# A change to a kernel

A Trainium2 kernel in Tile. Each change is traced through the code before it is run; then its result is given, and at the end why.

## The inputs

From the reference program:

~~~python
D_MODEL = 1024
BATCH = 1
SEQ = 256
DEPTH = 2
DEC_BATCH = 8
DEC_SEQ = 1
PAST_LEN = 2048
PAGE_SIZE = 128
N_MIXERS = 2
N_RWKV = (DEPTH + 1) // 2
N_RET = DEPTH // 2
RW_HEAD = 64
RW_HEADS = D_MODEL // RW_HEAD
RW_DECAY_LORA = 64
RW_AAA_LORA = 64
RW_GATE_LORA = 128
RW_GN_EPS = 64e-5
RET_HEADS = 4
RET_DK = D_MODEL // RET_HEADS
RET_DV = 2 * RET_DK
RET_CHUNK = 128
RET_GN_EPS = 1e-6
ROPE_BASE = 10000.0
D_FF = 2816
FFN_RES = 0.5
RMS_EPS = 1e-6
kernel_name = 'rwkv7_retnet_macaron_hybrid_step'
RWKV_KEYS = ('rw_mu', 'rw_w0', 'rw_w1', 'rw_w2', 'rw_a0', 'rw_a1', 'rw_a2', 'rw_g1', 'rw_g2',
             'rw_kk', 'rw_ka', 'rw_rk', 'rw_wr', 'rw_wk', 'rw_wv', 'rw_wo', 'rw_lnx_g', 'rw_lnx_b')
RET_KEYS = ('ret_wq', 'ret_wk', 'ret_wv', 'ret_wg', 'ret_wo')
~~~

The reference program's inputs, by name, type and shape:

~~~text
x_prompt: float32 [1, 256, 1024]
x_sample: float32 [8, 1, 1024]
state_rwkv_shift: float32 [1, 8, 1024]
state_rwkv_wkv: float32 [1, 8, 16, 64, 64]
state_ret: float32 [1, 8, 4, 256, 512]
ln_ffn1: float32 [2, 1024]
ff1_wg: float32 [2, 1024, 2816]
ff1_wu: float32 [2, 1024, 2816]
ff1_wd: float32 [2, 2816, 1024]
ln_mix: float32 [2, 1024]
ln_ffn2: float32 [2, 1024]
ff2_wg: float32 [2, 1024, 2816]
ff2_wu: float32 [2, 1024, 2816]
ff2_wd: float32 [2, 2816, 1024]
ln_final: float32 [1024]
rw_mu: float32 [1, 6, 1024]
rw_w0: float32 [1, 1024]
rw_w1: float32 [1, 1024, 64]
rw_w2: float32 [1, 64, 1024]
rw_a0: float32 [1, 1024]
rw_a1: float32 [1, 1024, 64]
rw_a2: float32 [1, 64, 1024]
rw_g1: float32 [1, 1024, 128]
rw_g2: float32 [1, 128, 1024]
rw_kk: float32 [1, 1024]
rw_ka: float32 [1, 1024]
rw_rk: float32 [1, 16, 64]
rw_wr: float32 [1, 1024, 1024]
rw_wk: float32 [1, 1024, 1024]
rw_wv: float32 [1, 1024, 1024]
rw_wo: float32 [1, 1024, 1024]
rw_lnx_g: float32 [1, 1024]
rw_lnx_b: float32 [1, 1024]
ret_wq: float32 [1, 1024, 1024]
ret_wk: float32 [1, 1024, 1024]
ret_wv: float32 [1, 1024, 2048]
ret_wg: float32 [1, 1024, 2048]
ret_wo: float32 [1, 2048, 1024]
~~~

## The kernel

This version passes the check below. Parts that the changes do not touch are left out, as marked.

~~~python
from contextlib import ExitStack
import numpy as np
import concourse.bacc as bacc
import concourse.bass as bass
import concourse.tile as tile
from concourse import mybir
from concourse.bass_utils import run_bass_kernel_spmd
F32 = mybir.dt.float32
F32R = mybir.dt.float32r
AF = mybir.ActivationFunctionType
ALU = mybir.AluOpType
AX = mybir.AxisListType
PSUM = bass.MemoryType.PSUM
D, T, NP, NS = 1024, 264, 256, 8
KT = D // 128
# ... lines 16 to 32 left out
class Step:
    def __init__(self, ctx, nc, tc, io):
# ... lines 35 to 49 left out
        self.a_p = e(tc.tile_pool(name="a", bufs=18))
# ... lines 51 to 71 left out
    def act(self, out, in_, func=AF.Copy, scale=1.0, bias=None):
        kw = {} if bias is None else dict(bias=bias)
        ins = self.nc.scalar.activation(out=out, in_=in_, func=func, scale=scale, **kw)
        table = TABLES.get(func, self.table)
        if table != self.table:
            self.tc.keep_in_program_order(ins)
        us = 0.05 + 0.000836 * cols(out) + 0.042 * (out.dtype == F32R) + 1.3 * (table != self.table)
        us += 0.093 * (isinstance(scale, bass.AP) + (bias is not None))
        self.spent("act", us, out, in_, scale)
        self.table = table
        return ins
# ... lines 83 to 85 left out
    def tt(self, out, a, b, op=ALU.mult):
        ins = self.nc.vector.tensor_tensor(out=out, in0=a, in1=b, op=op)
        self.pin(ins)
        self.spent("dve", 0.07 + 0.00104 * cols(out), out, a, b)
    def pool_tt(self, out, a, b, op=ALU.mult):
        self.nc.gpsimd.tensor_tensor(out=out, in0=a, in1=b, op=op)
        self.spent("pool", 0.15 + 0.0021 * cols(out), out, a, b)
    def stt(self, out, a, s, b, op0=ALU.mult, op1=ALU.mult):
        ins = self.nc.vector.scalar_tensor_tensor(out=out, in0=a, scalar=s, in1=b, op0=op0, op1=op1)
        self.pin(ins)
        self.spent("dve", 0.07 + 0.00104 * cols(out) + 0.06 * isinstance(s, bass.AP), out, a, b, s)
    def ts(self, out, a, s1, s2=None, op0=ALU.mult, op1=None):
# ... lines 98 to 109 left out
    def mm(self, out, lhsT, rhs, start=True, stop=True, behind=False):
        ins = self.nc.tensor.matmul(out=out, lhsT=lhsT, rhs=rhs, start=start, stop=stop)
        if behind:
            self.tc.keep_in_program_order(ins)
        m, n = cols(lhsT), cols(rhs) / 2400
        if rhs.dtype == F32R:
            us = n + 0.003
        elif m > 64:
            us = max(4 * n, 0.215)
        elif n > 0.2:
            us = 1.1 * n
        else:
            us = max(4 * n * 0.66, 0.09) if m > 32 and not behind else 0.035
        self.spent("pe", us, out, lhsT, rhs)
# ... lines 124 to 145 left out
    def wt(self, key, k, m, whole=False):
# ... lines 147 to 165 left out
    def weave(self, main, sides=()):
        self.sides, self.rank = list(sides), {}
        at = {}
# ... lines 169 to 259 left out
        self.one = cp.tile([128, 1], F32, name="one")
# ... lines 261 to 281 left out
    def ffn_steps(self, l, which, gain, tail):
        wg, wu, wd = (f"ff{which}_{n}.{l}" for n in ("wg", "wu", "wd"))
        xg = self.xg
        with self.tc.tile_pool(name=f"h{which}{l}", bufs=1) as hp:
# ... lines 286 to 293 left out
            def out(m):
                G, U = acc.pop((wg, m)), acc.pop((wu, m))
# ... lines 296 to 307 left out
            n0 = 3 if first else 2
# ... lines 309 to 314 left out
            for m in range(n0):
                out(m)
            for m in range(n0, FT):
# ... lines 318 to 321 left out
            for m in range(KT):
# ... lines 323 to 326 left out
                z = hp.tile([128, T], F32, tag="z", name="z", bufs=2)
                self.stt(z, ps, 0.5, rs)
                self.tt(self.x[:, m, :], z, self.x[:, m, :], ALU.add)
                self.feed(m, gain, tail)
    def final(self):
# ... lines 332 to 335 left out
        for f in (0, 6, 1, 7, 2, 3, 4, 5):
            (self.pool_tt if f >= 6 else self.tt)(self.xf[:, f, :], self.xf[:, f, :], rs)
# ... lines 338 to 349 left out
def pack_w(inp, order):
    U = -(-len(order) // UT)
    W = np.zeros((U * UT, 128, 128), np.float32)
    cache = {}
    for i, (key, k, m) in enumerate(order):
# ... lines 355 to 358 left out
def pack_par(inp):
# ... lines 360 to 363 left out
    cols += [inp["rw_" + n][0].reshape(-1) for n in ("w0", "a0", "kk", "ka", "rk", "lnx_g", "lnx_b")]
    return np.ascontiguousarray(np.concatenate([c.reshape(KT, 128) for c in cols], 0).T)
EXPMH = float(np.exp(-0.5))
class Rwkv(Step):
    def rw_consts(self, p):
# ... lines 369 to 371 left out
        self.ident = c[:, CST["ident"]:CST["ident"] + 128]
# ... lines 373 to 375 left out
        self.m_ak, self.m_up = col("m_ak", 64), col("m_up", 64)
        self.m_kq = col("m_ak", 128)
        self.eye2 = col("eye2", 64)
# ... lines 379 to 384 left out
    def rwkv(self, gain):
        nc, tc, ps_, late = self.nc, self.tc, self.ps, self.late
# ... lines 387 to 389 left out
        NC = NP // 64
        r4 = lambda t: t[:, 0:NP].rearrange("p (c t) -> p c t", c=NC)
        with ExitStack() as ctx:
            e = ctx.enter_context
            P1 = e(tc.tile_pool(name="rw1", bufs=1))
            P = e(tc.tile_pool(name="rw", bufs=2))
            self.rw_consts(P1)
            def slot(name, n=T, dt=F32, tag="m", bufs=None):
                return P.tile([128, SLOT], dt, tag=tag, name=name, bufs=bufs or NM)[:, 0:n]
            same = dict(vT="mx", yl="lw", z2="kkn", z0="ta")
            def tmp(name, n=T, bufs=2):
                tag = same.get(name, name)
                return P.tile([128, n if tag in ("bs", "mv", "sd4", "nm4") else SLOT], F32, tag=tag, name=name, bufs=bufs)[:, 0:n]
            def parts(x, where="mm"):
                h, l = (slot("part", T, F32R) if w == "m" else
                        self.a_p.tile([128, T + NS], F32R, tag="a", name="part")[:, 0:T] for w in where)
                self.act(h, x)
                self.tt(l, x, h, ALU.subtract)
                return h, l
            sh, xt = self.sh, self.xt
            hv = P1.tile([128, 4, KT], F32, name="hv")
            for i, k in enumerate(("w0", "a0", "ka")):
                self.ts(hv[:, i, :], v(k), 0.5)
# ... lines 413 to 419 stand in the diff
            for p0 in (32, 96):
                nc.gpsimd.memset(X[p0:p0 + 32, :, 0:32], 0.0)
            own = lambda e: slice(64 * e, 64 * e + 64)
            oth = lambda e: slice(64 - 64 * e, 128 - 64 * e)
            wide = lambda name: P.tile([128, 512], F32, tag="w", name=name, bufs=NW)
            def scaled(key, cols):
                ws = [self.wt(key, k, 0) for k in range(KT)]
                r2 = self.raw_p.tile([128, UT, 128], F32, tag="raw", name="raw2")
                for c0, c1, mu in cols:
                    m = v(f"mu.{mu}").unsqueeze(2).to_broadcast([128, KT, c1 - c0])
                    self.tt(r2[:, :, c0:c1], self.raw[:, :, c0:c1], m)
                h2, l2 = self.split(r2)
                return ws, [(h2[:, k, :], l2[:, k, :]) for k in range(KT)]
            acc, hid, mix, go = [], [], {}, {}
            hz = [slot("hz", T + 1) for f in range(KT)]
            xx = [slot("xx") for f in range(KT)]
# ... lines 436 to 442 stand in the diff
            flat = lambda t: t.rearrange("p f b -> p (f b)")
            st = [{} for f in range(KT)]
            rnr = [None, None]
            mark = self.mark
            def stream():
                loras = [scaled("wa1", ((0, 64, 1), (64, 128, 4))), scaled("rw_g1", ((0, 128, 5),))]
                acc.extend((ps_(), ps_()) for _ in loras)
                rs = None
                for k0, k1 in ((0, TU["RK"]), (TU["RK"], KT)):
                    for (W0, W2), (Y0, Y2) in zip(loras, acc):
                        for k in range(k0, k1):
                            self.mm3(Y0[:, 0:T], W0[k], xg[k], k == 0, k == KT - 1)
                            self.mm3(Y2[:, 0:T + NS], W2[k], xt[k], k == 0, k == KT - 1)
                            yield
                    if rs is None:
                        rs = self.rms()
                        for f in range(KT):
                            nc.gpsimd.memset(hz[f][:, 0:1], 0.0)
                            self.stt(hz[f][:, 1:T + 1], self.x[:, f, :], par("ln_mix.0", f), rs)
# ... lines 462 to 472 left out
                for g in range(2):
                    kp = [ps_()[:, 0:T] for _ in range(4)]
# ... lines 475 to 481 left out
                def vs(f):
                    p = ps_()[:, 0:T]
# ... lines 484 to 489 left out
                def rs_(f):
                    p = ps_()[:, 0:T]
# ... lines 492 to 494 left out
                    st[f]["rc"] = slot("rc")
                    self.act(st[f]["rc"], p)
                    self.act(dq[:, 4, f, :], p[:, NP:T])
                    mark(f"r{f}")
                    self.beside(TU["prep"], prep(f))
                for i in range(KT + TU["IL"]):
# ... lines 501 to 504 left out
                    if i >= TU["IL"]:
                        yield from vs(i - TU["IL"])
                g2.extend(self.wt("rw_g2", 0, f) for f in range(KT))
                po = {}
                def wo(m, k):
                    if k == 0:
                        po[m] = ps_()[:, 0:T]
                    self.mm3(po[m], self.wt("rw_wo", k, m), go[k], k == 0, k == KT - 1)
                n0, n1 = TU["n0"], TU["n1"]
                for k in range(KT - 1):
                    yield f"go{k}"
                    for m in range(n0):
                        wo(m, k)
                        yield
                for m in range(n0, n1):
                    for k in range(KT - 1):
                        wo(m, k)
                        yield
                yield f"go{KT - 1}"
                for m in range(KT):
                    for k in range(KT - 1 if m < n1 else 0, KT):
                        wo(m, k)
                        yield
# ... lines 528 to 537 stand in the diff
                for p in range(KT // 2):
                    self.beside(TU["head"] + TU["headf"] * p, heads2(p))
                self.beside(TU["decode"], decode())
            def mixes(name, mu):
                if TU["wait_" + name]:
                    yield TU["wait_" + name]
# ... lines 544 to 552 left out
            def prod(p, name, k, m):
                w = self.wt("rw_w" + name, k, m, name in WHOLE)
                if name in WHOLE:
                    self.mm(p, w, mix[name, k], k == 0, k == KT - 1)
                else:
                    self.mm3(p, w, mix[name, k], k == 0, k == KT - 1)
            def hidden(rs):
                for i, (Y0, Y2) in enumerate(acc):
                    z2 = tmp("z2", T + 1)
                    z0 = tmp("z0", T)
# ... lines 563 to 566 left out
                    self.tt(z0[:, 0:NP], z0[:, 0:NP], z2[:, 0:NP], ALU.add)
                    self.tt(z0[:, NP:T], z0[:, NP:T], Y2[:, T:T + NS], ALU.add)
                    if i == 0:
                        self.act(z0[0:64, :], z0[0:64, :], AF.Tanh)
                    else:
                        self.act(z0, z0, AF.Tanh, scale=0.5)
                        self.ts(z0, z0, 0.5, 0.5, ALU.mult, ALU.add)
                    hid.append(parts(z0, "aa" if i else "mm"))
                mark("hid")
                yield
            def gather(q, f, src):
                nc.gpsimd.tensor_copy(dq[:, q, f, :], src)
            def each(fn):
                for c in range(NC):
                    for e0 in EH:
                        fn(slice(e0, e0 + 64), c)
            def quarter(p):
                return p.rearrange("p (c s) -> p c s", c=NC)
            def k_out(g, kp):
                sqs = []
                for j in range(4):
                    f = 4 * g + j
                    st[f]["k"] = slot("k")
                    self.act(st[f]["k"], kp[j])
                    sq = self.a_p.tile([128, T + NS], F32, tag="a", name="sq")[:, 0:T]
# ... lines 592 to 596 left out
            def lengths(g, sqs):
                yield f"k{g}"
                ssq = ps_()
                for j in range(4):
                    self.mm(ssq[0:16, 0:T], self.hsel[:, 4 * g + j, :], sqs[j], j == 0, j == 3)
                rn = tmp("mx")[0:16]
                self.act(rn, ssq[0:16, 0:T], AF.Sqrt)
                self.ts(rn, rn, 1e-12, None, ALU.max)
                rnr[g] = slot("rnr")[0:16]
# ... lines 606 to 608 left out
            def rates():
                yield "hid"
                for f in range(KT):
                    s_ = st[f]
                    wh, wl = wa2[f]
                    (th, tl) = hid[0]
                    zw, za = ps_()[:, 0:T], ps_()[:, 0:T]
                    for z, p0 in ((zw, 0), (za, 64)):
                        s = slice(p0, p0 + 64)
                        self.mm(z, wh[s], th[s], True, False)
                        self.mm(z, wh[s], tl[s], False, False)
                        self.mm(z, wl[s], th[s], False, True)
                    lw, ta = tmp("lw"), slot("ta")
                    self.act(lw, zw, AF.Tanh, scale=0.5, bias=hv[:, 0, f:f + 1])
                    self.act(ta, za, AF.Tanh, scale=0.5, bias=hv[:, 1, f:f + 1])
                    self.ts(lw, lw, -0.5 * EXPMH, -0.5 * EXPMH, ALU.mult, ALU.add)
                    gather(0, f, lw[:, NP:T])
                    cc = slot("cc", 256)
                    nc.vector.tensor_tensor_scan(out=cc, data0=self.rst, data1=lw[:, 0:NP],
                                                 initial=0.0, op0=ALU.mult, op1=ALU.add)
# ... lines 629 to 640 stand in the diff
                yield f"rn{f // 4}"
                if f >= TU["SW"]:
                    yield "W0"
                if f >= 2:
                    yield f"stage{f - 2}"
                s_ = st[f]
                ta, cc, pp = s_["ta"], s_["cc"], s_["pp"]
                rb = ps_()[:, 0:T]
                self.mm(rb, selT[:, f, :], rnr[f // 4])
                kkn = tmp("kkn")
                self.stt(kkn, s_["k"], par("kk", f), rb)
                t_, kd = tmp("mx"), s_["k"]
                self.act(t_, ta, AF.Identity, scale=hv[:, 2, f:f + 1], bias=hv[:, 3, f:f + 1])
                self.tt(kd, t_, kd)
                u = ta
                self.stt(u, ta, 1.0, kkn, ALU.add, ALU.mult)
# ... lines 657 to 667 stand in the diff
                for c in range(NC):
                    for e0 in EH:
                        s, lo, hi = slice(e0, e0 + 64), slice(0, 32), slice(32, 64)
                        for r, i, j in ((lo, lo, 0), (hi, hi, 0), (hi, lo, 32)):
                            self.mm(pa[e0 + r.start:e0 + r.stop, c, j:j + 32], al[s, c, r], be[s, c, i])
                self.act(Ag[:, :, 4 * f:4 * f + 4].rearrange("p s n -> p n s"), pa[:, :, 0:32])
                for e0 in EH:
# ... lines 675 to 681 stand in the diff
                for f in range(KT):
                    yield f"A{f}"
                self.turn(A3.rearrange("p r s -> p s r"), Ag)
                for m in range(31, 0, -1):
                    n = 32 - m
                    o = tm[:, 0:n, 0:m]
                    self.tt(o, V[:, m:32, m:m + 1].to_broadcast([128, n, m]),
                            A3[:, m:m + 1, 0:m].to_broadcast([128, n, m]))
                    self.tt(V[:, m:32, 0:m], V[:, m:32, 0:m], o, ALU.add)
                    if TU["INVY"] and m % TU["INVY"] == 0:
                        yield
                Xd = tm
                self.turn(Xd.rearrange("p n i -> p i n"), V)
                mark("W0")
                for e0 in EH:
                    self.turn(AT[e0:e0 + 32], Xd[e0:e0 + 32])
                for e0 in EH:
                    self.act(X[e0 + 32:e0 + 64, :, 32:64], Xd[e0 + 32:e0 + 64])
                    self.act(X[e0:e0 + 32, :, 0:32], Xd[e0:e0 + 32])
                yield
                for g in range(2):
                    py = ps_().rearrange("p (n s) -> p n s", n=16)
                    for n in range(16):
                        for e0 in EH:
                            hi = slice(e0 + 32, e0 + 64)
                            self.mm(py[e0:e0 + 32, n], AT[hi, 16 * g + n], Xd[hi, 16 * g + n])
                    for e0 in EH:
                        self.act(V[e0:e0 + 32, 16 * g:16 * g + 16], py[e0:e0 + 32])
                    yield
                for g in range(2):
                    px = ps_().rearrange("p (n s) -> p n s", n=16)
                    for n in range(16):
                        for e0 in EH:
                            lo = slice(e0, e0 + 32)
                            self.mm(px[lo, n], AT[lo, 16 * g + n], V[lo, 16 * g + n])
                    for e0 in EH:
                        self.act(X[e0:e0 + 32, 16 * g:16 * g + 16, 32:64], px[e0:e0 + 32])
                    mark(f"X{g}")
                    yield
            def prep(f):
# ... lines 722 to 725 left out
                s_ = st[f]
                rc = s_["rc"]
                self.tt(s_["rho"], r4(rc), s_["rho"])
                mark(f"rho{f}")
                yield "W0"
                self.stt(rc, rc, par("rk", f), s_["bon"])
                s_["bon"] = rc
                mark(f"bon{f}")
                yield
            def values(f, pv):
                vt = st[f]["vt"] = slot("vt")
                self.act(vt, pv)
                mark(f"v{f}")
                gather(5, f, vt[:, NP:T])
            def heads2(p):
                fs = (2 * p, 2 * p + 1)
                s2 = [st[f] for f in fs]
# ... lines 743 to 749 stand in the diff
                            for e in range(2):
                                self.mm(*fn(i, c, e), start, stop, behind)
                                behind = True
                for f in fs:
# ... lines 754 to 809 stand in the diff
                    self.mm(pbo, self.bones, s_["bon"])
# ... lines 811 to 844 stand in the diff
                ys_ = [t.rearrange("p c s -> p (c s)") for t in Y]
                sq, yn = [], []
                for i, f in enumerate(fs):
                    yc = ps_()[:, 0:256]
                    self.mm(yc, self.centre, ys_[i])
                    sq.append(slot("sq", 256))
                    self.act(sq[i], yc, AF.Square)
                    yn.append(slot("yl"))
                    self.act(yn[i][:, 0:NP], yc, scale=par("lnx_g", f))
                pr = ps_()[:, 0:64]
                for i in range(2):
                    for c in range(NC):
                        self.mm(pr[32 * c:32 * c + 32], self.rows64[:, i], c64(sq[i])[:, c], i == 0, i == 1, behind=(i, c) != (0, 0))
                sd = slot("sd", 64)
                self.act(sd, pr, AF.Sqrt, bias=epsg)
                self.vec("reciprocal", sd, out=sd)
                rd = slot("rd", 256)
                self.tt(c64(rd), sd.unsqueeze(1).to_broadcast([128, NC, 64]), self.diag.unsqueeze(2).to_broadcast([128, NC, 64]))
                yield
                for i in range(2):
                    pr = ps_()[:, 0:256]
                    self.mm(pr, self.back[:, i], rd)
                    self.tt(yn[i][:, 0:NP], yn[i][:, 0:NP], pr)
                yield "samples"
                for f, yl in zip(fs, yn):
                    pg = ps_()[:, 0:T]
                    self.mm3(pg, g2[f], hid[1], True, True)
                    self.act(yl[:, NP:T], ysT[:, f, :], scale=par("lnx_g", f))
                    self.stt(yl, yl, par("lnx_b", f), st[f]["bon"], ALU.add, ALU.add)
                    self.tt(yl, yl, pg)
# ... lines 875 to 877 left out
                if fs[1] == KT - 1:
                    self.late.dma_start(self.io["pwkv"], sto)
                yield
            def by_rows(qs):
                pq = ps_()[:, 0:384].rearrange("p (q k) -> p q k", q=6)
                for q in qs:
                    for e0 in EH:
                        s = slice(e0, e0 + 64)
                        self.mm(pq[s, q], flat(dq[s, q]), self.ident[s, s])
                self.act(R6[:, qs[0]:qs[-1] + 1], pq[:, qs[0]:qs[-1] + 1])
            def decode():
                yield "W0"
                self.act(flat(dq[:, 0]), flat(dq[:, 0]), AF.Exp)
                for f in range(KT):
                    yield f"r{f}"
                pr2, y = (P1.tile([128, 2, KT * NS], F32, name=n) for n in ("pr2", "yd"))
                fl = lambda q: flat(dq[:, q])
                for i in range(2):
                    self.tt(pr2[:, i], fl(2 + i), fl(4))
                self.tt(fl(4), fl(0), fl(4))
                yield "X1"
                def load(i):
                    S = big("dS").rearrange("p (n v) -> p n v", v=64)
                    nc.gpsimd.dma_start(S, self.io["wkvt"][:, 1024 * i:1024 * i + 1024].rearrange("p (n v) -> p n v", v=64))
                    return S
                po = ps_()[:, 0:128].rearrange("p (q n) -> p q n", q=2)
                for h in range(2):
# ... lines 905 to 921 stand in the diff
                        self.mm(po[own(e), :, 32 * h:32 * h + 32], y[:, h], self.pick[:, e])
                self.act(fl(1), po[:, 0])
                pbr = ps_()[:, 0:128].rearrange("p (q n) -> p q n", q=2)
                self.mm(pbr.rearrange("p q n -> p (q n)"), self.bones, pr2.rearrange("p q n -> p (q n)"))
                for f in range(KT):
                    yield f"v{f}"
                self.tt(y[:, 0], fl(1), pbr[:, 0])
                self.tt(y[:, 1], fl(5), pbr[:, 1])
                self.tt(y[:, 0], y[:, 0], po[:, 1], ALU.add)
                self.tt(y[:, 0], y[:, 0], y[:, 1], ALU.add)
                yield 0.2
                pc = ps_()[:, 0:64]
                self.mm(pc, self.centre, y[:, 0])
# ... lines 935 to 937 left out
                pq = ps_()[:, 0:64]
                self.mm(pq, self.bones, y[:, 1])
# ... lines 940 to 954 left out
    def new_states(self, pool):
        nc, R6 = self.nc, self.R6
        yield 8.0
        for i in range(64 // NV):
            vs, cols_ = part_of(i)
            Sd, t1, t2 = (by_value(pool.tile([128, 1024], F32, tag=n, name=n)) for n in ("Sd", "t1", "t2"))
            self.tc.keep_in_program_order(nc.sync.dma_start(Sd, by_value(self.io["wkv"][:, cols_])))
            for t, q, s in ((t1, 2, R6[:, 1, vs]), (t2, 3, R6[:, 5, vs])):
# ... lines 963 to 966 left out
            for a, op in ((R6[:, 0, :].unsqueeze(1).to_broadcast([128, NV, 64]), ALU.mult), (t1, ALU.add), (t2, ALU.add)):
                self.tt(Sd, Sd, a, op)
                yield 3.0
            self.late.dma_start(by_value(self.io["swkv"][:, cols_]), Sd)
NV = 16
def by_value(t):
# ... lines 973 to 980 stand in the diff
CST = {}
_c = 0
for _k, _w in (("ident", 128), ("bones", 128), ("hsel", 128), ("m_ak", 64), ("m_up", 64), ("eye2", 64), ("centre", 128),
               ("rows64", 64), ("back", 256), ("diag", 4), ("pick", 128), ("rst", 256)):
    CST[_k] = _c
    _c += _w
NCST = _c
def consts():
    c = np.zeros((128, NCST), np.float32)
# ... lines 990 to 994 left out
    put("ident", np.eye(128))
    put("bones", h[:, None] == h[None, :])
    hs = np.zeros((128, KT, 16))
# ... lines 998 to 1000 left out
    put("m_ak", q[:, None] < s)
    put("m_up", q[:, None] <= s)
    put("eye2", q[:, None] == s)
    put("centre", np.eye(128) - (h[:, None] == h[None, :]) / 64)
    r64, bk = np.zeros((128, 2, 32)), np.zeros((128, 2, 128))
    for i in range(2):
        for e in range(2):
            r64[64 * e:64 * e + 64, i, 2 * i + e] = 1 / 64
            bk[p % 32 == 2 * i + e, i, 64 * e:64 * e + 64] = 1
# ... lines 1010 to 1018 stand in the diff
    put("rst", r.reshape(128, 256))
    sel = np.zeros((16, KT, 2, 64), np.float32)
    for f in range(KT):
        for e in range(2):
            sel[2 * f + e, f, e] = 1
    return c, sel.reshape(16, KT, 128)
def pack_wkv(s):
    return np.ascontiguousarray(s.reshape(NS, KT, 2, 64 * 64).transpose(2, 1, 0, 3).reshape(128, 4096))
def pack_wkvt(s):
    return np.ascontiguousarray(s.reshape(NS, KT, 2, 64, 64).transpose(2, 4, 1, 0, 3).reshape(128, 4096))
def unpack_wkv(a):
    return np.ascontiguousarray(a.reshape(2, KT, NS, 64, 64).transpose(2, 1, 0, 3, 4).reshape(NS, 16, 64, 64))
RH, DK, DV = 4, 256, 512
class Ret(Rwkv):
    def states(self, pool):
        self.S_p, self.S = pool, []
    def load(self):
        i = len(self.S)
        if i < RH * NS:
# ... lines 1038 to 1041 left out
    def state(self, h, b):
        return self.S[h * NS + b]
# ... lines 1044 to 1048 left out
    def retnet(self, gain):
        nc, tc, ps_ = self.nc, self.tc, self.ps
        xg = self.xg
        with ExitStack() as ctx:
            e = ctx.enter_context
            P1 = e(tc.tile_pool(name="rt1", bufs=1))
            P = e(tc.tile_pool(name="rt", bufs=2))
            c = P1.tile([128, NRC], F32, name="rcst")
            nc.sync.dma_start(c, self.io["rcst"])
            col = lambda k, n: c[:, RC[k]:RC[k] + n]
            ident = col("ident", 128)
            dmat = col("dmat", RH * 384).rearrange("p (h n) -> p h n", h=RH)
            kdec = col("kdec", RH * 2).rearrange("p (h j) -> p h j", h=RH)
            sel = P1.tile([128, NS, 128], F32R, name="sel")
            s128 = P1.tile([128, NS], F32, name="s128")
            self.tt(s128, ident[:, 0:NS], ident[:, 32:32 + NS], ALU.add)
            self.act(sel, s128.unsqueeze(2).to_broadcast([128, NS, 128]))
            vrs = [P1.tile([128, DV], F32R, name=f"vr{i}") for i in range(2)]
# ... lines 1067 to 1069 left out
            def tmp(name, n=T, bufs=2, dt=F32):
                return P.tile([128, n], dt, tag=name, name=name, bufs=bufs)
            eps = P1.tile([128, 1], F32, name="eps")
            nc.gpsimd.memset(eps, 1e-6)
            cosr, sinr = (P1.tile([128, T], F32, name=n) for n in ("cosr", "sinr"))
            oT = {}
            ho = {}
            def stream():
                first = [ps_()[:, 0:T] for i in range(2)]
# ... lines 1079 to 1086 left out
                for h in range(RH):
# ... lines 1088 to 1096 left out
                    for m in range(4):
                        p = yield from gemm("ret_wv", 4 * h + m)
                        t = tmp("vT", T, 4)
# ... lines 1100 to 1103 left out
                    for g in ((), (0,), (1,), (2, 3))[h]:
# ... lines 1105 to 1107 left out
                        for m in range(4 * g, 4 * g + 4):
                            p = yield from gemm("ret_wg", m)
                            t = tmp("gt", T, 4)
# ... lines 1111 to 1113 left out
                n0, k3 = 4, 4 * (RH - 1)
                po = {}
                def part(m, k0, k1):
                    if k0 == 0:
                        po[m] = ps_()[:, 0:T]
# ... lines 1119 to 1213 left out
            def decode(h, q, k, vr):
# ... lines 1215 to 1222 left out
                for j0 in range(0, NS // 2, GROUP):
                    for b in range(2 * j0, 2 * (j0 + GROUP)):
                        yield f"S{h * NS + b}"
                        S = self.state(h, b)
                        pv = ps_()
# ... lines 1228 to 1237 left out
                    for j in range(last, j0 - 1, -1):
                        for kt in (1, 0):
                            for r in (1, 0):
                                g = 64 * kt + 32 * r
                                self.mm(po[g:g + 32, :], qm[:, kt, 2 * j + r, :], self.state(h, 2 * j + r)[:, kt, :],
                                        j0 == 0 and j == last, last == NS // 2 - 1 and j == j0,
                                        behind=(j, kt, r) != (last, 1, 1))
# ... lines 1245 to 1289 left out
def ret_consts():
# ... lines 1291 to 1294 left out
    half = DK // 2
# ... lines 1296 to 1302 left out
    d, kd = [], []
# ... lines 1304 to 1312 left out
def emit(tc, nc, io):
    with ExitStack() as ctx:
# ... lines 1315 to 1321 left out
        with tc.tile_pool(name="rows", bufs=1) as rp:
            s.rows_for(rp)
            s.rwkv("ln_ffn2.0")
            with tc.tile_pool(name="new", bufs=1) as np_:
                s.ffn(0, 2, "ln_ffn1.1", sides=[s.new_states(np_)])
        with tc.tile_pool(name="S", bufs=NSB) as sp:
# ... lines 1328 to 1368 left out
~~~

## The check

Each version is built for the chip and then run in the instruction-level simulator with its race detector on. The run must end, and the outputs must be finite and agree with the reference within bounds. A version can fail by a data race, a semaphore race, a deadlock, NaN or inf, wrong values, a read of memory that it has not written, or a refusal by the build. The simulator fills memory that was never written with NaN and refuses most reads of bytes that still belong to an earlier tile. Tile gives a tile its slot at its first write; tiles of one tag take their slots in the order in which the code first writes them, while other ready work may be reordered; a deadlock over slots is found when the kernel is built. The race detector takes semaphore waits and drains, with what follows from them, as order. Queue order serves between TensorE's matmuls and transposes, except in the row-tile case below; on another engine it does not order a compute instruction's write after an earlier compute instruction's read, whatever the distance. It also counts as data races, when nothing orders them, two engines on one PSUM bank and 32-partition quadrant, reads included; two matmuls from different row tiles of one tiling mode into one bank and quadrant; and two Pool instructions in which different Q7 cores both read or both write the same 16 partitions, the cores being counted from each operand's start partition. A wait on an engine's compute instruction covers its earlier compute instructions. Most reads of SBUF or PSUM bytes last written under another tensor's name are refused, padding included.

## Change 1, to the kernel above

~~~diff
--- before.py
+++ after.py
@@ -413,7 +413,8 @@
             self.ts(hv[:, 3, :], v("ka"), -0.5, 1.0, ALU.mult, ALU.add)
             epsg = P1.tile([128, 1], F32, name="epsg")
             nc.gpsimd.memset(epsg, 64e-5)
-            big = lambda name: P.tile([128, 1024], F32, tag="big", name=name, bufs=3)
+            big = lambda name: P.tile([128, 1024], F32, tag="big", name=name, bufs=NBIG)
+            kept = lambda name, n=T: self.a_p.tile([128, T + NS], F32, tag="a", name=name)[:, 0:n]
             selT = big("selT")[0:16].rearrange("p (f n) -> p f n", f=KT)
             nc.scalar.dma_start(selT, self.io["selT"])
             X = P1.tile([128, 32, 64], F32, name="X")
@@ -436,7 +437,7 @@
             sho = P1.tile([128, KT, 1 + NS], F32, name="sho")
             dq = P1.tile([128, 6, KT, NS], F32, name="dq")
             PL = P1.tile([128, NC, KT], F32, name="PL")
-            Ag = P1.tile([128, 32, 32], F32, name="Ag")
+            Ag, AT = (big(k).rearrange("p (a b) -> p a b", b=32) for k in ("Ag", "AT"))
             sto = P1.tile([128, KT, 64], F32, name="sto")
             ysT = P1.tile([128, KT, NS], F32, name="ysT")
             R6 = self.R6
@@ -528,10 +529,9 @@
                     self.tt(self.x[:, m, :], po[m], self.x[:, m, :], ALU.add)
                     self.feed(m, gain)
             wa2, g2 = [], []
-            A3, AT = (P1.tile([128, 32, 32], F32, name=k) for k in ("A3", "AT"))
             def mixed(name, mu, f):
                 whole = name in WHOLE or name == "v"
-                x = slot("x" + name) if whole else tmp("mx")
+                x = kept("xv") if name == "v" else slot("x" + name) if whole else tmp("mx")
                 self.stt(x, xx[f], par(f"mu.{mu}", f), hz[f][:, 1:T + 1], ALU.mult, ALU.add)
                 mix[name, f] = x if whole else parts(x, TU["w" + name])
             def heads():
@@ -629,12 +629,12 @@
                     self.spent("dve", 0.34, cc, lw)
                     yield
                     cc = quarter(cc)
-                    pp = slot("pp", 260).rearrange("p (c t) -> p c t", c=NC)
-                    nc.gpsimd.memset(pp[:, :, 0:1], 1.0)
-                    self.act(pp[:, :, 1:65], cc, AF.Exp)
+                    pr = P.tile([128, 512], F32, tag="pr", name="pr", bufs=KT).rearrange("p (c i t) -> p c i t", c=NC, i=2)
+                    pp = pr[:, :, 1]
+                    self.act(pp, cc, AF.Exp)
                     self.act(cc, cc, AF.Exp, scale=-1.0)
-                    nc.gpsimd.tensor_copy(PL[:, :, f:f + 1], pp[:, :, 64:65])
-                    s_.update(ta=ta, cc=cc, pp=pp)
+                    nc.gpsimd.tensor_copy(PL[:, :, f:f + 1], pp[:, :, 63:64])
+                    s_.update(ta=ta, cc=cc, pp=pp, pr=pr)
                     mark(f"rate{f}")
             def stage(f):
                 yield f"rate{f}"
@@ -657,11 +657,12 @@
                 gather(1, f, kkn[:, NP:T])
                 nc.gpsimd.tensor_scalar(out=dq[:, 2, f, :], in0=u[:, NP:T], scalar1=-0.5, scalar2=None, op0=ALU.mult)
                 gather(3, f, kd[:, NP:T])
-                al, be, ka = (quarter(slot(n, 256)) for n in ("al", "be", "ka"))
-                self.stt(al, r4(kkn), -1.0, pp[:, :, 0:64])
+                al, be, ka = quarter(kept("al", 256)), quarter(slot("be", 256)), quarter(slot("ka", 256))
+                self.stt(al[:, :, 1:64], r4(kkn)[:, :, 1:64], -1.0, pp[:, :, 0:63])
+                nc.gpsimd.tensor_scalar(out=al[:, :, 0:1], in0=r4(kkn)[:, :, 0:1], scalar1=-1.0, scalar2=None, op0=ALU.mult)
                 self.stt(be, r4(u), 0.5, cc)
                 self.tt(ka, r4(kd), cc)
-                s_.update(rho=pp[:, :, 1:65], bon=kd, al=al, be=be, ka=ka)
+                s_.update(rho=pp, bon=kd, al=al, be=be, ka=ka)
                 mark(f"stage{f}")
                 yield
                 pa = quarter(ps_()[:, 0:256])
@@ -675,7 +676,7 @@
                     self.act(AT[e0 + 32:e0 + 64, 4 * f:4 * f + 4], pa[e0 + 32:e0 + 64, :, 32:64])
                 mark(f"A{f}")
             def inverse():
-                V, tm = (big(n).rearrange("p (a b) -> p a b", b=32) for n in ("V", "tm"))
+                V, tm, A3 = (big(n).rearrange("p (a b) -> p a b", b=32) for n in ("V", "tm", "A3"))
                 flat32 = lambda t: t.rearrange("p a b -> p (a b)")
                 nc.gpsimd.memset(V, 0.0)
                 nc.gpsimd.memset(flat32(V)[:, 0:1024:33], 1.0)
@@ -743,7 +744,7 @@
                 side = lambda i, e: oth(e) if i else own(e)
                 two = lambda: [ps_(), ps_()]
                 c64 = lambda t, n=NC: t.rearrange("p (c s) -> p c s", c=n)
-                part64 = lambda name, n=NC: c64(self.a_p.tile([128, T + NS], F32, tag="a", name=name)[:, 0:64 * n], n)
+                both = lambda name: big(name).rearrange("p (i c h s) -> p i c h s", i=2, c=NC, h=2)
                 def quads(fn, chunks=range(NC), start=True, stop=True, behind=False):
                     for c in chunks:
                         for i in range(2):
@@ -754,56 +755,51 @@
                     yield f"rho{f}"
                 if p > 1:
                     yield f"sums{p - 2}"
-                pk = two()
-                half = lambda t, h: (lambda i, c, e: t[i][side(i, e), 128 * c + 64 * h:128 * c + 64 * h + 64])
-                for h, q in ((0, "al"), (1, "rho")):
-                    quads(lambda i, c, e: (half(pk, h)(i, c, e), s2[i]["ka"][own(e), c], s2[i][q][own(e), c]))
-                KQ = [wide("KQ") for i in range(2)]
+                for i, f in enumerate(fs):
+                    self.pool_tt(s2[i]["pr"][:, :, 0], self.eye2.unsqueeze(1).to_broadcast([128, NC, 64]),
+                                 PL[:, :, f:f + 1].to_broadcast([128, NC, 64]))
+                pk, pz = two(), ps_().rearrange("p (i c s) -> p i c s", i=2, c=NC)
+                c128 = lambda t, n=NC: t.rearrange("p (c h s) -> p c h s", c=n, h=2)
+                quads(lambda i, c, e: (c128(pk[i])[side(i, e), c], s2[i]["ka"][own(e), c], s2[i]["pr"][own(e), c]))
+                quads(lambda i, c, e: (pz[side(i, e), i, c], s2[i]["ka"][own(e), c], s2[i]["al"][own(e), c]))
+                mask = lambda m, n: m.unsqueeze(1).to_broadcast([128, n, 64])
+                kQ, KA = both("kQ"), wide("KA").rearrange("p (i c s) -> p i c s", i=2, c=NC)
                 for i in range(2):
-                    self.tt(KQ[i].rearrange("p (c n) -> p c n", c=NC), pk[i].rearrange("p (c n) -> p c n", c=NC),
-                            self.m_kq.unsqueeze(1).to_broadcast([128, NC, 128]))
-                yield
-                PI = [c64(slot("PI", 256)) for i in range(2)]
-                for i, f in enumerate(fs):
-                    self.pool_tt(PI[i], self.eye2.unsqueeze(1).to_broadcast([128, NC, 64]), PL[:, :, f:f + 1].to_broadcast([128, NC, 64]))
+                    self.act(kQ[:, i, :, 0], c128(pk[i])[:, :, 0])
+                    self.tt(kQ[:, i, :, 1], c128(pk[i])[:, :, 1], mask(self.m_up, NC))
+                eights = lambda t: t.rearrange("p i c s -> p (i c) s")
+                self.tt(eights(KA), eights(pz), mask(self.m_ak, 2 * NC))
+                yield
                 pb = two()
-                quads(lambda i, c, e: (pb[i][side(i, e), 64 * c:64 * c + 64], s2[i]["be"][own(e), c], PI[i][own(e), c]))
-                quads(lambda i, c, e: (pb[i][side(i, e), 256 + 64 * c:320 + 64 * c], s2[i]["be"][own(e), c], s2[i]["rho"][own(e), c]))
-                bT, M1 = [part64("bT") for i in range(2)], [part64("M1") for i in range(2)]
+                quads(lambda i, c, e: (c128(pb[i])[side(i, e), c], s2[i]["be"][own(e), c], s2[i]["pr"][own(e), c]))
+                bM = both("bM")
                 for i in range(2):
-                    self.act(bT[i], c64(pb[i][:, 0:256]))
-                    self.tt(M1[i], c64(pb[i][:, 256:512]), self.m_up.unsqueeze(1).to_broadcast([128, NC, 64]))
+                    self.act(bM[:, i, :, 0], c128(pb[i])[:, :, 0])
+                    self.tt(bM[:, i, :, 1], c128(pb[i])[:, :, 1], mask(self.m_up, NC))
                 yield
                 pa = ps_()[:, 0:384].rearrange("p (i c s) -> p i c s", i=2, c=NC - 1)
                 quads(lambda i, c, e: (pa[own(e), i, c - 1], s2[i]["al"][own(e), c], self.ident[own(e), own(e)]), range(1, NC))
-                aT = [part64("aT", NC - 1) for i in range(2)]
-                for i in range(2):
-                    self.act(aT[i], pa[:, i])
+                zA = both("zA")
+                self.act(zA[:, :, 1:, 1], pa)
                 yield f"v{fs[1]}"
-                pv = two()
-                quads(lambda i, c, e: (half(pv, 1)(i, c, e), s2[i]["ka"][own(e), c], PI[i][own(e), c]))
-                quads(lambda i, c, e: (half(pv, 0)(i, c, e), r4(s2[i]["vt"])[own(e), c], self.ident[own(e), own(e)]))
-                VK = [wide("VK") for i in range(2)]
-                for i in range(2):
-                    self.act(VK[i], pv[i])
-                yield
-                pz = two()
-                quads(lambda i, c, e: (pz[i][own(e), 64 * c:64 * c + 64], half(KQ, 0)(i, c, e), half(VK, 0)(i, c, e)))
-                z = [part64("z") for i in range(2)]
-                for i in range(2):
-                    self.act(z[i], c64(pz[i][:, 0:256]))
+                pv = ps_().rearrange("p (i c s) -> p i c s", i=2, c=NC)
+                quads(lambda i, c, e: (pv[side(i, e), i, c], r4(s2[i]["vt"])[own(e), c], self.ident[own(e), own(e)]))
+                vs_ = wide("vs").rearrange("p (i c s) -> p i c s", i=2, c=NC)
+                self.act(eights(vs_), eights(pv))
+                yield
+                pz = ps_().rearrange("p (i c s) -> p i c s", i=2, c=NC)
+                quads(lambda i, c, e: (pz[own(e), i, c], KA[side(i, e), i, c], vs_[side(i, e), i, c]))
+                self.act(zA.rearrange("p i c h s -> p (i c) h s")[:, :, 0], eights(pz))
                 yield f"X{p // 2}"
                 if p:
                     yield f"sums{p - 1}"
                 p3 = two()
-                quads(lambda i, c, e: (p3[i][side(i, e), 64 * c:64 * c + 64], X[own(e), 4 * fs[i] + c], z[i][own(e), c]))
-                quads(lambda i, c, e: (p3[i][side(i, e), 192 + 64 * c:256 + 64 * c], X[own(e), 4 * fs[i] + c], aT[i][own(e), c - 1]),
-                      range(1, NC))
-                WT = [wide("WT") for i in range(2)]
+                quads(lambda i, c, e: (c128(p3[i])[side(i, e), c - 1], X[own(e), 4 * fs[i] + c], zA[own(e), i, c]), range(1, NC))
+                quads(lambda i, c, e: (p3[i][side(i, e), 384:448], X[own(e), 4 * fs[i] + c], zA[own(e), i, c, 0]), (0,), behind=True)
+                WT = big("WT").rearrange("p (i n) -> p i n", i=2)
                 for i in range(2):
-                    self.act(WT[i][:, 0:448], p3[i][:, 0:448])
-                w = [c64(t[:, 0:256]) for t in WT]
-                Ta = [c64(t[:, 256:448], NC - 1) for t in WT]
+                    self.act(WT[:, i, 0:448], p3[i][:, 0:448])
+                w = lambda i, c, e: WT[side(i, e), i, 128 * c - 128:128 * c - 64] if c else WT[side(i, e), i, 384:448]
                 for f, s_ in zip(fs, s2):
                     yield f"bon{f}"
                     pbo = ps_()[:, 0:T]
@@ -811,34 +807,32 @@
                     self.tt(s_["bon"], pbo, s_["vt"])
                 yield
                 pl = two()
-                for n0, t in ((0, bT), (192, M1)):
-                    quads(lambda i, c, e: (pl[i][own(e), n0 + 64 * c - 64:n0 + 64 * c], Ta[i][side(i, e), c - 1], t[i][side(i, e), c]),
-                          range(1, NC))
-                Ls, Ly = ([c64(slot(n, 192), NC - 1) for i in range(2)] for n in ("Ls", "Ly"))
+                quads(lambda i, c, e: (c128(pl[i][:, 0:384], NC - 1)[own(e), c - 1], WT[side(i, e), i, 128 * c - 64:128 * c], bM[side(i, e), i, c]),
+                      range(1, NC))
+                L = big("L")[:, 0:768].rearrange("p (i c h s) -> p i c h s", i=2, c=NC - 1, h=2)
                 for i in range(2):
-                    self.tt(Ls[i], c64(pl[i][:, 0:192], NC - 1), PI[i][:, 1:NC], ALU.add)
-                    self.tt(Ly[i], c64(pl[i][:, 192:384], NC - 1), s2[i]["rho"][:, 1:NC], ALU.add)
+                    self.tt(L[:, i], c128(pl[i][:, 0:384], NC - 1), s2[i]["pr"][:, 1:NC], ALU.add)
                 yield
                 pg = two()
                 for q in range(2):
                     for c in range(NC):
                         at = lambda i, e: pg[i][own(e), 256 * q + 64 * c:256 * q + 64 * c + 64]
-                        quads(lambda i, c, e: (at(i, e), *((half(VK, 0)(i, c, e), half(KQ, 1)(i, c, e)) if q else
-                                                          (half(VK, 1)(i, c, e), half(VK, 0)(i, c, e)))), (c,), True, False, q + c > 0)
-                        quads(lambda i, c, e: (at(i, e), *((w[i][side(i, e), c], M1[i][side(i, e), c]) if q else
-                                                          (bT[i][side(i, e), c], w[i][side(i, e), c]))), (c,), False, True, True)
-                G, Y = ([c64(slot(n, 256)) for i in range(2)] for n in ("G", "Y"))
-                for t, n0 in ((G, 0), (Y, 256)):
-                    for i in range(2):
-                        self.act(t[i], c64(pg[i][:, n0:n0 + 256]))
+                        quads(lambda i, c, e: (at(i, e), *((vs_[side(i, e), i, c], kQ[side(i, e), i, c, 1]) if q else
+                                                          (kQ[side(i, e), i, c, 0], vs_[side(i, e), i, c]))), (c,), True, False, q + c > 0)
+                        quads(lambda i, c, e: (at(i, e), *((w(i, c, e), bM[side(i, e), i, c, 1]) if q else
+                                                          (bM[side(i, e), i, c, 0], w(i, c, e)))), (c,), False, True, True)
+                GY = [wide("GY") for i in range(2)]
+                G, Y = ([c64(t[:, n:n + 256]) for t in GY] for n in (0, 256))
+                for i in range(2):
+                    self.act(GY[i], pg[i])
                 mark(f"sums{p}")
                 pS, pY = (ps_()[:, 0:384].rearrange("p (i c s) -> p i c s", i=2, c=NC - 1) for _ in range(2))
                 for c in range(1, NC):
                     yield
-                    quads(lambda i, c, e: (pS[own(e), i, c - 1], Ls[i][own(e), c - 1], G[i][own(e), c - 1]), (c,))
+                    quads(lambda i, c, e: (pS[own(e), i, c - 1], L[own(e), i, c - 1, 0], G[i][own(e), c - 1]), (c,))
                     for i in range(2):
                         self.tt(G[i][:, c] if c < NC - 1 else sto[:, fs[i]], pS[:, i, c - 1], G[i][:, c], ALU.add)
-                    quads(lambda i, c, e: (pY[own(e), i, c - 1], G[i][own(e), c - 1], Ly[i][own(e), c - 1]), (c,))
+                    quads(lambda i, c, e: (pY[own(e), i, c - 1], G[i][own(e), c - 1], L[own(e), i, c - 1, 1]), (c,))
                 yield
                 for i in range(2):
                     self.tt(Y[i][:, 1:NC], pY[:, i], Y[i][:, 1:NC], ALU.add)
@@ -905,17 +899,16 @@
                     K = big("kkr")
                     nc.gpsimd.memset(K, 0.0)
                     Ss = [load(2 * h + j) for j in range(2)]
-                    for q in range(2):
-                        nc.gpsimd.tensor_copy(K.rearrange("p (j n) -> p j n", j=2)[:, :, q:512:34],
-                                              fl(1 + 3 * q)[:, 32 * h:32 * h + 32].rearrange("p (j n) -> p j n", j=2))
-                    K = K.rearrange("p (j n m) -> p j n m", j=2, m=32)
+                    K = K.rearrange("p (f n) -> p f n", f=4)
+                    for e in range(2):
+                        for q in range(2):
+                            nc.gpsimd.tensor_copy(K[own(e), :, 16 * e + q:256:34][:, :, 0:NS], dq[own(e), 1 + 3 * q, 4 * h:4 * h + 4])
+                    K = K.rearrange("p f (b m) -> p f b m", b=NS)
                     yield TU["dS"]
                     pr = ps_()[:, 0:64]
-                    for n in range(16):
-                        for j in range(2):
-                            for e in range(2):
-                                g = 64 * j + 32 * e
-                                self.mm(pr[g:g + 32], K[own(e), j, n], Ss[j][own(e), n], n == 0, n == 15, behind=(n, j, e) != (0, 0, 0))
+                    for b in range(NS):
+                        for f in range(4):
+                            self.mm(pr[32 * f:32 * f + 32], K[:, f, b], Ss[f // 2][:, NS * (f % 2) + b], b == 0, b == NS - 1, behind=b + f > 0)
                     self.act(y[:, h], pr)
                     yield 0.2
                     for e in range(2):
@@ -973,8 +966,9 @@
     return t.rearrange("p (v k) -> p v k", v=NV)
 def part_of(i):
     return slice(NV * i, NV * i + NV), slice(NV * i * 64, NV * (i + 1) * 64)
-NM = 60
-NW = 10
+NM = 40
+NW = 8
+NBIG = 8
 TU = dict(PEF=1.0, DVEF=1.0, ACTF=1.5, LP=0.5, LD=0.12, LA=0.15, SLACK=0.2, AHEAD=1, wk='mm', wr='mm', wv='mm', IL=8, pin_stream=0, pin_hidden=1, pin_rates=0, pin_mixes=0, pin_lengths=0, pin_stage=0, pin_inverse=0, pin_prep=1, pin_head=0, pin_saved=0, vp='r7', hv=0, hw=1, hidden=8, rates=7, mixr=1, mixv=5, inverse=0, saved=4, prep=3, head=2, headf=0.01, decode=9, lengths=3, stage=7, by_step=0, HE=0, wait_r=None, wait_v='k0', PW=4, dS=5.0, SW=8, RK=3, INVY=8, pre=3.5, n0=3, n1=4)
 WHOLE = "krv"
 SLOT = 266
@@ -1010,9 +1004,9 @@
     put("rows64", r64.reshape(128, 64))
     put("back", bk.reshape(128, 256))
     put("diag", p[:, None] // 32 == np.arange(4)[None, :])
-    pk = np.zeros((2, 2, 2, 8, 2, 2, 2, 2, 2, 8))
-    for j, e, i, b, q in np.ndindex(2, 2, 2, 8, 2):
-        pk[j, e, i, b, q, e, q, j, i, b] = 1
+    pk = np.zeros((4, 2, 8, 2, 2, 2, 4, 8))
+    for f, e, b, q in np.ndindex(4, 2, 8, 2):
+        pk[f, e, b, q, e, q, f, b] = 1
     put("pick", pk.reshape(128, 128))
     r = np.ones((128, 4, 64))
     r[:, :, 0] = 0
~~~

### Trace

1. Hunks in the diff's order.
- `big` goes from 3 to `NBIG` slots. `kept` allocates `[128, T+NS]` from pool `a_p`, tag "a" (18 slots).
- `Ag` and `AT` leave `P1` for tag "big".
- The `P1` tiles `A3` and `AT` go; the `xv` mix goes to `kept`.
- `rates` writes `pr`, tag "pr", 8 slots of 512, viewed (c, i, t); `pp` is the i=1 half.
- `stage` writes `al` in two instructions; `rho=pp`.
- `A3` becomes a "big" tile.
- `part64` becomes `both`, a "big" tile (i, c, h, s).
- `heads2` is rewritten with banks `pk[2]`, `pz`, `pb[2]`, `pa`, `pv`, a second `pz`, `p3[2]`, `pl[2]`, `pg[2]`, and tiles `kQ`, `KA`, `bM`, `zA`, `vs_`, `WT`, `L`, `GY`.
- `decode` has a new layout of `K`, with full 128-row matmuls.
- `NM` is 40, `NW` 8, `NBIG` 8; `pick` is reshaped.

2. `al`: does the shifted product equal the old one? Formerly `pp` held a leading 1.0 and then the exponentials, and `al` used columns 0:64. Now `al[:, :, 1:64]` uses `pp[:, :, 0:63]`, and column 0 is `-kkn` from the Pool engine. Token 0 is multiplied by 1, token 1 by exp(cc[0]), token 63 by exp(cc[62]). `PL` takes column 63, formerly 64, the same last exponential. The Pool operands are in SBUF. Values agree, and `al` is fully written.

3. `pr`: who writes half 0 before it is read? `self.pool_tt(s2[i]["pr"][:, :, 0], ...)` does so in `heads2`, before `s2[i]["pr"][own(e), c]` feeds `pk`. Half 1 is written by `self.act(pp, cc, AF.Exp)`. All 8 `f` have their own slot, so none is recycled early.

4. `decode` indices. `K` is memset, then viewed (f=4, n=256). For e=1, q=1 the columns are 17, 51, ..., 255: eight values, `b*32 + 2b + 17`. For e=0, q=0 they are 0, ..., 238, again eight. So block b holds column m = 16e+2b+q. `pr[32f : 32f+32]` sums over b with lhsT `K[:, f, b]` (128x32) and rhs `Ss[f // 2][:, 8*(f % 2) + b]`. `pk[f, e, b, q, e, q, f, b] = 1` selects row 32f+16e+2b+q, which matches. Every matmul has all 128 rows, so there is one row tile. Values hold.

5. `decode` Pool neighbours. `nc.gpsimd.memset(K, 0.0)` covers partitions 64..79 with core 4, while a copy into `K[own(1)]`, counted from its start partition, covers them with core 0. Does something order them? Tile tracks write-after-write dependencies, and the GPSIMD page of the Trainium skill requires a semaphore wait where a Pool instruction reads partitions that a different core wrote in the preceding one. Whether one is emitted for this same-engine pair is not shown by a printed line. It stays open, as a secondary doubt.

6. `heads2`, two-bank matmuls. `side = lambda i, e: oth(e) if i else own(e)`. For `pk[i][side(i, e)]`, lhsT and rhs are on rows `own(e)`. For i=0: rows 0-63 to partitions 0-63, rows 64-127 to 64-127. For i=1: rows 0-63 to 64-127, rows 64-127 to 0-63, but in another bank, `pk[1]`. Within a bank each quadrant therefore has one row tile. `pb`, `p3`, `pl` and `pg` are likewise indexed by i. `pa[own(e), i, c - 1]` has rows `own(e)` to the same partitions for both i, so its shared bank is consistent as well.

7. `pz`, the newly shared bank: `ps_().rearrange("p (i c s) -> p i c s", i=2, c=NC)`. With c=4 and s=64 this is 2*4*64 = 512 fp32, exactly one 2 KiB bank for both i. The statement is `quads(lambda i, c, e: (pz[side(i, e), i, c], s2[i]["ka"][own(e), c], s2[i]["al"][own(e), c]))`. First trip, c=0, in the printed order i then e:
- (0,0): rows 0-63, partitions 0-63, columns 0-63.
- (0,1): rows 64-127, partitions 64-127, columns 0-63.
- (1,0): rows 0-63, partitions `oth(0)` = 64-127, columns 256-319.
- (1,1): rows 64-127, partitions `oth(1)` = 0-63, columns 256-319.
So (0,1) and (1,0) write quadrants 2 and 3 of one bank from row tiles 64 and 0, back to back. (0,0) and (1,1) do this in quadrants 0 and 1. The pattern repeats for c=1, 2, 3.

8. Does anything order those pairs? All are 64x64 tiles of one mode, on TensorE. The columns are disjoint, so there is no data dependency between them; `behind` only fixes program order. The PSUM page of the Trainium skill says that different row tiles may not access one bank at the same time and that software must synchronise them; measured, two such writes into one bank and quadrant raise the collision. Tile gives two TensorE instructions queue order only, which does not serve across row tiles. No wait stands between consecutive matmuls of `quads`. The suspicion leads to a failure.

9. The same layout recurs. `pv[side(i, e), i, c]` with rows `own(e)` is the same crossing in one bank. The second `pz[own(e), i, c]` takes rows `side(i, e)`: for e=0, i=0 rows 0-63 and i=1 rows 64-127 both go to partitions 0-63. The removed code had `pk`, `pv` and `pz` all from `two()`, one bank per i, which kept these apart.

10. Unwritten bytes. `zA[.., c=0, h=1]` is never written, but c=0 reads only `zA[own(e), i, c, 0]`. `WT[:, i, 0:448]` copies `p3` columns 0:384 (c=1..3) and 384:448 (c=0), all written. `L` covers 768 columns, both its halves from `pl` plus `pr`. These close.

11. Slots of "big": could the build stop first? The tiles are `selT`, `Ag`, `AT`, `V`, `tm`, `A3`, then `kQ`, `bM`, `zA`, `WT`, `L` per pair, and three in each `decode` half. `Ag`, `A3`, `V`, `tm` and `AT` free when the inverse ends, without needing a later "big" tile. Pair p waits for `sums{p - 2}` at its start, and pair 1 waits for `sums0` before `p3`. With pairs 0 and 1 at `zA`, six are held, and `WT` of pair 0 makes seven; `L` of pair 0 comes only after that pair's last read of `zA`. A `decode` half placed in between could add three, but the weaving code is left out, so no cycle is shown. The "a" pool gains `xv` and `al` and loses `bT`, `M1`, `aT` and `z`; its total cannot be formed.

12. Forecast: the shared `pz`, `pv` and second `pz` banks take matmuls from both row tiles into the same quadrants with no wait, on every schedule that issues `heads2`. The first `pz` is met first. The Pool memset doubt is only possible and of the same class; a slot deadlock at build is the main alternative. The expected result is a data race in PSUM.

Verdict before the run: it fails with a data race (chance of passing: 6 in 100).

### Result

The version failed with a data race.

~~~text
PsumBankConflict: PSUM bank conflict (core 0): PE WRITE(ps_3654) and the earlier PE WRITE(ps_3654) both use PSUM bank 4, partitions 64-95, and nothing orders them: the earlier instruction is PE instruction #2095 and engine PE is only synchronized with PE instructions through #2058. PSUM collision: two Tensor Engine matmuls from different row tiles (stationary operands at SBUF partitions 64 and 0, tiling mode 64x64) write the same PSUM bank quadrant (partitions 64-127 and 64-127) without ordering. The PE array runs different row tiles of one tiling mode concurrently; on trn2 this is NRT error 1004 (PSUM_COLLISION) at 4 or more fp32 columns per matmul and silently wrong sums at 1-2 columns.
Prior Instruction I-3672 :  PE Matmult out=[dt.float32@ps_3654_set+32768:[[512, 64], [1, 64]]] in=[dt.float32@al_3018_set+17408:[[272, 64], [1, 64]], dt.float32@ka_3020_set+17024:[[266, 64], [1, 64]]] start_tensor_calc=True stop_tensor_calc=True tile_size=(64, 64) tile_position=(64, 64) 
Current Instruction I-3673 :  PE Matmult out=[dt.float32@ps_3654_set+33024:[[512, 64], [1, 64]]] in=[dt.float32@al_3102_set:[[272, 64], [1, 64]], dt.float32@ka_3104_set:[[266, 64], [1, 64]]] start_tensor_calc=True stop_tensor_calc=True tile_size=(64, 64) tile_position=(0, 64) 
~~~

## Trying a fix

Steps 7 to 9 found it: I-3672 is (i=0, e=1) at tile (64, 64), I-3673 is (i=1, e=0) at (0, 64), 256 columns along `ps_3654`. A repair must give each quadrant one row tile; `side` governs all three shared banks and every reader.

~~~diff
--- before.py
+++ after.py
@@ -742,5 +742,5 @@
                 fs = (2 * p, 2 * p + 1)
                 s2 = [st[f] for f in fs]
-                side = lambda i, e: oth(e) if i else own(e)
+                side = lambda i, e: own(e)
                 two = lambda: [ps_(), ps_()]
                 c64 = lambda t, n=NC: t.rearrange("p (c s) -> p c s", c=n)
~~~

Rows `own(e)` now always write partitions `own(e)`, so `pz`, `pv` and the second `pz` get one row tile per quadrant. Producers and readers of `KA`, `vs_`, `kQ`, `bM` and `WT` move together, so the products keep their values. Bank and slot counts stay as they were, and the build had already passed with them. The crossed tiles of i=1 are given up. What remains is a hidden fault, chiefly the Pool copies into `K[own(e)]` of step 5. Chance of passing: 77 in 100.

The patched version passed the check.

The run confirms the cause: with `side` as `own(e)` the collision is gone, and no second fault shows; the patched version was not run on a chip. The patch cures all three shared banks, the latter two untested alone. It gives up the crossed tiles of i=1, also in `pk`, `pb`, `p3`, `pl` and `pg`, whose separate banks were safe. The "must" of the try is too strong: a wait between the two row tiles, or one bank for each i as before the change, would also keep them apart. "Every reader" is false: `p3` reads `zA[own(e), i, c]`, already independent of `side`.

## Why change 1 failed

The PSUM page of the Trainium skill decides it: different row tiles of one tiling mode may not write one bank and quadrant unordered, and by the rules of the check queue order does not serve there. Before the change, `pk`, `pv` and `pz` came from `two()`, one bank for each i, which kept the crossed row tiles apart. By the skill page and the message a chip would be harmed, with error 1004 at 64 fp32 columns (not run on a chip).

The trace in hindsight. The forecast was right. Steps 7 and 8 decided it. Step 9's crossings in `pv` and the second `pz` were not reported, but the patched version removes them as well, through the same line. It keeps `big`, `NBIG` and `decode` untouched. Both versions were built, so the slot deadlock that step 11 weighed does not occur. The Pool doubt of step 5 is not borne out: the check counts such an unordered pair as a data race and reported none. Steps 5 and 11 rested partly on unprinted ordering and weaving lines.

To carry over. When a change merges separate PSUM banks into one, list the stationary operand's row tile for every matmul that writes each bank and quadrant; disjoint columns do not help where two row tiles of one tiling mode meet without a wait.
